# A change to a kernel

A Trainium2 kernel in raw Bass. Each change is traced through the code before it is run; then its result is given, and at the end why.

## The inputs

From the reference program:

~~~python
D_MODEL = 1024
BATCH = 1
SEQ = 512
DEPTH = 1
DEC_BATCH = 1
DEC_SEQ = 64
PAST_LEN = 256
CHUNK = 64
GLA_HEADS = 4
GLA_DK = 64
GLA_DV = 128
GLA_LOWRANK = 16
GLA_TAU = 16.0
GLA_BLOCK = 16
ATT_HEADS = 8
ATT_KV_HEADS = 2
ATT_HD = 64
IDX_HEADS = 4
IDX_DIM = 64
TOPK_MAX = 256
D_FF = 2816
EPS = 1e-6
GLA_QK = GLA_HEADS * GLA_DK
GLA_V = GLA_HEADS * GLA_DV
ATT_Q = ATT_HEADS * ATT_HD
ATT_KV = ATT_KV_HEADS * ATT_HD
MIX_WIDTH = GLA_V + ATT_Q
IN_WIDTH = 2 * GLA_QK + GLA_V + GLA_LOWRANK + GLA_V + ATT_Q + 2 * ATT_KV + IDX_HEADS * IDX_DIM + IDX_DIM + IDX_HEADS
kernel_name = 'hybrid_gla_dsa_macaron_stream_step'
_drawn_inputs = setup_inputs
def setup_inputs(seed: int = 0) -> dict:
    key = jax.random.key(seed)
    ks = iter(jax.random.split(key, 40))
    f32 = jnp.float32
    def nrm(shape, scale):
        return jax.random.normal(next(ks), shape, f32) * scale
    def gain(shape):
        return 1.0 + 0.02 * jax.random.normal(next(ks), shape, f32)
    D = D_MODEL
    return {
        'x_prompt': nrm((BATCH, SEQ, D), 1.0),
        'x_sample': nrm((DEC_BATCH, DEC_SEQ, D), 1.0),
        'c_prompt': nrm((BATCH, D), 1.0),
        'c_sample': nrm((DEC_BATCH, D), 1.0),
        'cache_k': nrm((DEPTH, DEC_BATCH, PAST_LEN, ATT_KV_HEADS, ATT_HD), 1.0),
        'cache_v': nrm((DEPTH, DEC_BATCH, PAST_LEN, ATT_KV_HEADS, ATT_HD), 1.0),
        'cache_idx_k': nrm((DEPTH, DEC_BATCH, PAST_LEN, IDX_DIM), 1.0),
        'state_gla': nrm((DEPTH, DEC_BATCH, GLA_HEADS, GLA_DK, GLA_DV), 0.5),
        'w_ada': nrm((DEPTH, D, 9 * D), 0.5 * D ** -0.5),
        'b_ada': nrm((DEPTH, 9 * D), 0.02),
        'g_ffn1': gain((DEPTH, D)),
        'w1_gate': nrm((DEPTH, D, D_FF), D ** -0.5),
        'w1_up': nrm((DEPTH, D, D_FF), D ** -0.5),
        'w1_down': nrm((DEPTH, D_FF, D), D_FF ** -0.5),
        'g_mix': gain((DEPTH, D)),
        'w_in': nrm((DEPTH, D, IN_WIDTH), D ** -0.5),
        'w_a2': nrm((DEPTH, GLA_LOWRANK, GLA_QK), GLA_LOWRANK ** -0.5),
        'b_a': nrm((DEPTH, GLA_QK), 0.1),
        'g_gla': gain((DEPTH, GLA_DV)),
        'g_q': gain((DEPTH, ATT_HD)),
        'g_k': gain((DEPTH, ATT_HD)),
        'w_out': nrm((DEPTH, MIX_WIDTH, D), MIX_WIDTH ** -0.5),
        'g_ffn2': gain((DEPTH, D)),
        'w2_gate': nrm((DEPTH, D, D_FF), D ** -0.5),
        'w2_up': nrm((DEPTH, D, D_FF), D ** -0.5),
        'w2_down': nrm((DEPTH, D_FF, D), D_FF ** -0.5),
        'g_out': gain((DEPTH, D)),
    }
def setup_inputs(seed=0):
    import zlib
    import numpy as np
    out = dict(_drawn_inputs(seed))
    spreads = {}
    factors = {'cache_k': 23.844,
     'state_gla': 3.783,
     'g_ffn1': 8.0,
     'g_gla': 179.603,
     'g_q': 200.0,
     'g_k': 25.048,
     'g_ffn2': 22.531,
     'g_out': 21.742,
     'cache_v': 8.0,
     'cache_idx_k': 6.005}
    for name, (base, spread) in spreads.items():
        noise = np.random.default_rng([zlib.crc32(name.encode()), seed]).standard_normal(out[name].shape)
        drawn = base * np.exp(spread * noise) if base else spread * noise
        out[name] = __import__('jax').numpy.asarray(drawn.astype(out[name].dtype))
    for name, factor in factors.items():
        out[name] = (out[name] * factor).astype(out[name].dtype)
    return out
~~~

## The kernel

This version passes the check below. Parts that the changes do not touch are left out, as marked.

~~~python
from contextlib import ExitStack
import numpy as np
import concourse.bass as bass
from concourse import mybir
ALU = mybir.AluOpType
ACT = mybir.ActivationFunctionType
F32 = mybir.dt.float32
F32R = mybir.dt.float32r
I32 = mybir.dt.int32
P = 128
D = 1024
KD = D // P
# ... lines 13 to 16 left out
T = NPROMPT + NSAMPLE
HALF = T // 2
# ... lines 19 to 49 left out
def program(nc, I, O):
    with ExitStack() as ctx:
# ... lines 52 to 60 left out
        gains = place("gains", [P, 4, KD])
        scalars = place("scalars", [P, 8])
        from_shift = gains[:, 0, 0:4].rearrange("p (j s) -> p j s", j=2)
# ... lines 64 to 67 left out
        rstd = place("rstd", [P, T])
# ... lines 69 to 116 left out
        after = at[0]
# ... lines 118 to 149 left out
        aux = ctx.enter_context(nc.psum_tensor("aux", [P, 4, 512], F32))
        def sem(name):
            return ctx.enter_context(nc.semaphore(name))
        def accumulator(b):
            return acc[:, 2 * b:2 * b + 2, 0:HALF]
        def wide(b):
            return aux[:, 2 * b:2 * b + 2, 0:HALF]
# ... lines 157 to 160 left out
        unused_products = aux[:, 2:4, :]
# ... lines 162 to 168 left out
        def halves(ap):
            return ap.rearrange("p (a n) -> p a n", a=2)
        small_in, x_in, mixer_in = sem("small_in"), sem("x_in"), sem("mixer_in")
        units_in = [sem(f"units_in{n}") for n in range(KD)]
        cond_in, cond_row_in, row_made, row_kept, last_square = (
            sem(n) for n in ("cond_in", "cond_row_in", "row_made", "row_kept", "last_square"))
        raw_in = [sem(f"raw_in{n}") for n in range(2)]
        ada_in = [sem(f"ada_in{n}") for n in range(2)]
        rounded, split, used = sem("rounded"), sem("split"), sem("used")
        cond_ready, cond_all_ready, start_sum, ada_step, ada_kept = (
            sem(n) for n in ("cond_ready", "cond_all_ready", "start_sum", "ada_step", "ada_kept"))
        mod_ready, shift_ready = sem("mod_ready"), sem("shift_ready")
        shift_column, xs_rounded, xs_ready, late_used, late_out = (
            sem(n) for n in ("shift_column", "xs_rounded", "xs_ready", "late_used", "late_out"))
        consts_ready, sq_ready, sumsq_ready, ss_ready, rms_ready, rstd_ready, scaled, shifted, h_ready = (
            sem(n) for n in ("consts_ready", "sq_ready", "sumsq_ready", "ss_ready", "rms_ready", "rstd_ready",
                             "scaled", "shifted", "h_ready"))
        silu_ready, g_full, g_rounded, g_ready, x_part, x_added, square_made = (
            sem(n) for n in ("silu_ready", "g_full", "g_rounded", "g_ready", "x_part", "x_added", "square_made"))
        z_ready, mix_rounded, mix_ready = sem("z_ready"), sem("mix_rounded"), sem("mix_ready")
        iw_made, iw_ready, logit_made, relu_ready, logit_used = (
            sem(n) for n in ("iw_made", "iw_ready", "logit_made", "relu_ready", "logit_used"))
        top_found, top_taken = sem("top_found"), sem("top_taken")
        za_made, log_ready, decay_ready, exp_ready, gla_in_ready = (
            sem(n) for n in ("za_made", "log_ready", "decay_ready", "exp_ready", "gla_in_ready"))
        qk_sq, qk_ss, qk_rms, qk_rstd, qk_wide, qk_ready, keys_joined = (
            sem(n) for n in ("qk_sq", "qk_ss", "qk_rms", "qk_rstd", "qk_wide", "qk_ready", "keys_joined"))
        v_turned, v_ready = sem("v_turned"), sem("v_ready")
        v_made, v_kept, k_made, tok_ready, block_ready, attn_even, attn_made, attn_ready, u_made, s_ready, inter_made, o_ready, s_first = (
            sem(n) for n in ("v_made", "v_kept", "k_made", "tok_ready", "block_ready", "attn_even", "attn_made", "attn_ready", "u_made",
                             "s_ready", "inter_made", "o_ready", "s_first"))
        o_within, attn_zero, q_zero, q_apart = sem("o_within"), sem("attn_zero"), sem("q_zero"), sem("q_apart")
        gla_sq, gla_ss, gla_rms, gla_rstd, gla_wide, gla_scaled, gla_done = (
            sem(n) for n in ("gla_sq", "gla_ss", "gla_rms", "gla_rstd", "gla_wide", "gla_scaled", "gla_done"))
        s_made, s_biased, p_exp, pT_made, pT_ready, pv_made, att_ready = (
            sem(n) for n in ("s_made", "s_biased", "p_exp", "pT_made", "pT_ready", "pv_made", "att_ready"))
        inverse_ready, inverse_turned, inverse_kept = (
            sem(n) for n in ("inverse_ready", "inverse_turned", "inverse_kept"))
        y_ready, y_gained, y_pool_ready = sem("y_ready"), sem("y_gained"), sem("y_pool_ready")
        Y_POOL, Y_VECTOR = (1, 3, 6), (0, 2, 4, 5, 7)
        stored, y_stored = sem("stored"), sem("y_stored")
        act_step, vec_step = sem("act_step"), sem("vec_step")
        FFN1, DOWN1, Z0, WOUT, FFN2, DOWN2 = np.cumsum([0, 2 * NF, 4 * KD, NZ, KD, 2 * NF]).tolist()
        SLOTS = len(TILES) * HEADS
        STEPS = T // GBLOCK
        PAIRS = SLOTS // 2
        BESIDE_Z = 12
        FIRST_UNIT = 14
        MIX_ORDER = (4, 5, 6, 7, 0, 1, 2, 3)
        def gla_steps(p):
            return list(range(5 * (p - BESIDE_Z), 5 * (p - BESIDE_Z) + 5)) if p < PAIRS else []
        def addition_place(n):
            return acc[:, 1 + n // 2 % 2 * 2, 2 * P * (n % 2):2 * P * (n % 2 + 1)]
        def pair_of(unit, quarter):
            place_in_order = 4 * (unit - FIRST_UNIT) + quarter - 4
            return (place_in_order // 2, place_in_order % 2) if place_in_order >= 0 else (-1, place_in_order % 2)
        def tile_of(p):
            return ATTENTION_ORDER[p // PER_KV]
        def turned_group(p):
            return (p - 5) // PER_KV if p >= 5 and (p - 5) % PER_KV == 0 else None
        def state_slot(n):
            return (n + n // (NPROMPT // GBLOCK)) % 9
        def first_free(n):
            return n - 7 + n // (NPROMPT // GBLOCK)
        block = ctx.enter_context(nc.Block())
        @block.sync
        def _(sp):
            def load(u, slot, source, nk=KD):
                sp.wait_ge(split, u + 1)
                sp.dma_start(raw[:, slot, 0:nk, :], source.rearrange("p (k n) -> p k n", k=nk)).then_inc(raw_in[slot], 16)
            def load_pair(p):
                for j in range(2):
                    sp.wait_ge(ada_step, p * 4 + (2 * j - 2 + SPARE))
                    sp.dma_start(ada[:, j, :], I["w_ada_rows"][p * 2 + j]).then_inc(ada_in[j], 16)
            def load_ffn(n, first, down_first):
                w_gate, w_up, w_down = I[f"w{n}_gate"], I[f"w{n}_up"], I[f"w{n}_down"]
                with sp.Fori(1 if n == 1 else 0, NF) as f:
# ... lines 246 to 268 left out
            sp.dma_start(gains[:, :, :], I["gains"]).then_inc(small_in, 16)
# ... lines 270 to 303 left out
            for k in range(KD):
                if k in Y_POOL:
                    sp.wait_ge(y_pool_ready, Y_POOL.index(k) + 1)
                else:
                    sp.wait_ge(y_ready, Y_VECTOR.index(k) + 1)
# ... lines 309 to 312 left out
        def _(pool):
# ... lines 314 to 334 left out
                with pool.Fori(0, count // 2) as i:
                    for s in range(2):
                        low_half(i * 2 + (first + s), s)
            for s in range(2):
                low_half(s, s)
            ahead(FFN1, DOWN1, KD)
            paired(Z0 + 2, NZ - 2)
            pool.wait_ge(gla_in_ready, 2)
            pool.wait_ge(split, Z0 + NZ + CREDIT)
            for r in range(2):
                if r:
                    pool.wait_ge(q_zero, 1)
                rows = slice(GLA_DK * (1 - r), GLA_DK * (2 - r))
                pool.memset(q_half[rows, :, r, :], 0.0).then_inc(q_zero, 1)
            pool.wait_ge(q_zero, 2)
            paired(Z0 + NZ, 2)
            pool.wait_ge(z_ready, NZ + SPARE)
            pool.wait_ge(split, WOUT + 2 + CREDIT)
            pool.memset(attn[:, :, :, :], 0.0).then_inc(attn_zero, 1)
            pool.wait_ge(attn_zero, 1)
            pool.wait_ge(mixer_in, MIXER_LOADS)
            for i, (t0, nt, _, _) in enumerate(TILES):
                for half in range(nt // (4 * GBLOCK)):
                    blocks = slice(4 * half, 4 * half + 4)
                    pool.wait_ge(tok_ready, i + 1)
                    if i:
                        pool.wait_ge(u_made, 4 * i - 2 + 2 * half)
                    pool.tensor_tensor(
                        k_block[0:nt, blocks, :],
                        k_tok[0:nt, :].rearrange("p (o n) -> p o n", o=1).to_broadcast([nt, 4, 2 * P]),
                        c("block", nt)[:, blocks].rearrange("p (n o) -> p n o", o=1).to_broadcast([nt, 4, 2 * P]),
                        ALU.mult).then_inc(block_ready, 1)
            paired(WOUT + 2, KD)
            ahead(FFN2, DOWN2, 0)
# ... lines 369 to 375 stand in the diff
            for s in (z_ready, silu_ready):
                act.sem_inc(s, SPARE)
            def settle(ins):
                steps[0] += 1
                ins.then_inc(act_step, 1)
                act.wait_ge(act_step, steps[0])
            def round_unit(n, u, slot, nk=KD):
                act.wait_ge(raw_in[slot], n)
                act.wait_ge(used, u + 1)
                act.activation(w_hi[:, slot, 0:nk, :], raw[:, slot, 0:nk, :], ACT.Copy).then_inc(rounded, 1)
            def round_next(u, slot, nk=KD):
                round_unit(16 * (u // 2 + 1), u, slot, nk)
            def rms(n):
                for half in range(2):
                    act.wait_ge(ss_ready, 2 * n + half + 1)
                    act.activation(rstd[:, HALF * half:HALF * (half + 1)], aux[:, half, 0:HALF], ACT.Sqrt, bias=eps,
                                   scale=1.0 / D).then_inc(rms_ready, 1)
            def unnormed(n, d):
                act.wait_ge(mod_ready, n)
                act.wait_ge(x_added, KD * (n - 1) + d + 1 + SPARE)
                for sample, cols in enumerate((slice(0, NPROMPT), slice(NPROMPT, T))):
                    ins = act.activation(h_hi[:, d, cols], x[:, d, cols], ACT.Copy, scale=mod[:, KD * (3 * n + 1) + d, sample:sample + 1])
                ins.then_inc(xs_rounded, 1)
            def last_squares(n):
                act.wait_ge(x_added, KD * n + SPARE)
                act.wait_ge(sumsq_ready, (KD - 1) * (n + 1) - 1 + SPARE)
                for half in range(2):
                    cols = slice(HALF * half, HALF * (half + 1))
                    act.activation(tmp_b[:, 1, cols], x[:, KD - 1, cols], ACT.Square).then_inc(last_square, 1)
            def norm(n, shift_at):
                act.preload_act_table(ACT.Sqrt)
                if n:
                    last_squares(n)
                    unnormed(n, KD - 1)
# ... lines 410 to 413 left out
                for k in range(KD):
                    if n == 0 and k % 2 == 0:
                        act.wait_ge(row_made, k // 2 + 1)
                        act.activation(start_row[0:2, k // 2 % 2, :], aux[0:2, 2 + k // 2 % 2, :], ACT.Copy).then_inc(row_kept, 1)
# ... lines 418 to 432 left out
            def ffn(n, first, down_first, next_size):
                done = NF * (n - 1)
                def silu(f):
                    act.wait_ge(used, f * 2 + (first + 1 + CREDIT))
                    act.wait_ge(g_full, f + (done + SPARE))
                    act.activation(halves(tmp_a[:, 0, :]), accumulator(0), ACT.Silu).then_inc(silu_ready, 1)
# ... lines 439 to 444 left out
                def silu_beside():
                    act.wait_ge(used, first + 3 + CREDIT)
                    act.wait_ge(g_full, 1 + (done + SPARE))
                    act.activation(halves(tmp_a[:, 0, :]), wide(0), ACT.Silu).then_inc(silu_ready, 1)
# ... lines 449 to 480 left out
            for k in range(KD):
# ... lines 482 to 486 left out
                else:
                    for half in range(2):
                        cols = slice(HALF * half, HALF * (half + 1))
# ... lines 490 to 500 left out
            def kept_beside(j):
                act.wait_ge(used, Z0 + 2 + j + 1 + CREDIT)
                act.activation(halves(z[:, 2 + j, :]), wide(j), ACT.Copy).then_inc(z_ready, 1)
            def index_weights():
                act.wait_ge(iw_made, 1)
                act.activation(iw[:, 0:3, :], aux[:, 0, 0:96].rearrange("p (i n) -> p i n", i=3), ACT.Copy,
                               scale=(IDX_HEADS * HD) ** -0.5)
                act.activation(iw[0:NSAMPLE, 3, :], aux[0:NSAMPLE, 0, 96:128], ACT.Copy,
                               scale=(IDX_HEADS * HD) ** -0.5).then_inc(iw_ready, 1)
            def positive_logits(m):
# ... lines 511 to 514 left out
                act.activation(tmp_a[0:nq, m % 2, 0:nk], aux[0:nq, 1 + m % 3, 0:nk], ACT.Relu).then_inc(relu_ready, 1)
            def log_decay():
                for j in range(2):
                    act.wait_ge(za_made, j + 1)
                    ins = act.activation(halves(exp_q[:, j, :]), wide(j), ACT.Identity, bias=b_a[:, j:j + 1])
# ... lines 520 to 534 left out
            def values_by_token():
                act.wait_ge(v_turned, 1)
                act.activation(v_prompt[:, :, :], aux[:, 0, :].rearrange("p (i n) -> p i n", i=4), ACT.Copy).then_inc(v_ready, 1)
                act.activation(v_sample[0:NSAMPLE, 2, :], aux[0:NSAMPLE, 1, 0:P], ACT.Copy).then_inc(v_ready, 1)
            def qk_root():
                act.wait_ge(qk_ss, 5)
                act.activation(halves(rstd[0:10, :]), aux[0:10, 2:4, 0:HALF], ACT.Sqrt, bias=eps[0:10, :],
                               scale=1.0 / HD).then_inc(qk_rms, 1)
            def queries_apart():
                act.wait_ge(gla_in_ready, 2)
                for r in range(2):
                    rows = slice(GLA_DK * r, GLA_DK * (r + 1))
                    act.activation(q_half[rows, :, r, :], z[rows, GQ:GQ + 2, :], ACT.Copy).then_inc(q_apart, 1)
# ... lines 548 to 557 left out
            def turned(m):
# ... lines 559 to 563 left out
                src = aux[:, 3, :].rearrange("p (n q) -> p n q", n=4)
                if rest:
                    act.activation(probs_t[0:rest, m % 4, full, 0:nq], src[0:rest, full, 0:nq], ACT.Copy)
                act.activation(probs_t[:, m % 4, 0:full, 0:nq], src[:, 0:full, 0:nq], ACT.Copy).then_inc(pT_ready, 1)
            def inverse_copied(g):
# ... lines 569 to 572 left out
                act.activation(inverse_t[:, :, 0:nq], aux[:, 3, :].rearrange("p (r q) -> p r q", r=4)[:, :, 0:nq],
                               ACT.Copy).then_inc(inverse_kept, 1)
# ... lines 575 to 615 left out
            for u in range(4, NZ):
# ... lines 617 to 620 left out
                act.activation(halves(z[:, u, :]), accumulator(u % 2),
                               ACT.Silu if GR <= u < GR + 4 else ACT.Copy).then_inc(z_ready, 1)
                between(u, 3)
            def kept_values(i):
# ... lines 625 to 628 left out
                act.activation(v_tok[0:nt, i % 2, :], acc[0:nt, 0, :], ACT.Copy).then_inc(v_kept, 1)
            def kept_keys(i):
# ... lines 631 to 634 left out
                act.activation(k_tok[0:nt, :], acc[0:nt, 0, 0:2 * P], ACT.Copy).then_inc(tok_ready, 1)
            def gla_out(i):
                t0, nt, _, _ = TILES[i]
                act.wait_ge(inter_made, min(8 * (i + 1), STEPS))
                act.activation(z[:, GV:GV + 4, t0:t0 + nt], acc[:, 2, :].rearrange("p (h n) -> p h n", h=4)[:, :, 0:nt],
                               ACT.Copy).then_inc(o_ready, 1)
# ... lines 641 to 652 left out
            def gla_root(t):
                t0, nt, _, _ = TILES[t]
                sums_of = acc[0:4, 0, 0:nt] if t < SAMPLE else aux[0:4, 0, 0:nt]
                act.wait_ge(gla_ss, t + 1)
                act.activation(rstd[0:4, t0:t0 + nt], sums_of, ACT.Sqrt, bias=eps[0:4, :], scale=1.0 / GLA_DV).then_inc(gla_rms, 1)
            kept_values(0)
            for p in range(BESIDE_Z, PAIRS + 2):
                steps_here = gla_steps(p)
                if p == BESIDE_Z:
                    pair_begun(p)
                    kept_keys(0)
                    pair_ended(p)
                    for n in steps_here:
                        gla_step(n)
                else:
                    for q in range(5):
                        if q == 0:
                            pair_begun(p)
                        if q == 2:
                            pair_ended(p)
                        for n in steps_here[q:q + 1]:
                            gla_step(n)
            act.wait_ge(att_ready, len(TILES))
            for k in range(4, KD):
                act.activation(mix_hi(k), z[:, AQ + k - 4, :], ACT.Copy).then_inc(mix_rounded, 1)
            act.wait_ge(gla_done, len(TILES))
            for k in range(GLA_HEADS):
                act.activation(mix_hi(k), z[:, GV + k, :], ACT.Copy).then_inc(mix_rounded, 1)
            for d in range(KD):
                round_next(WOUT + 2 + d, d % 2)
                if d < KD - 1:
                    unnormed(2, d)
            norm(2, 6 * KD)
            ffn(2, FFN2, DOWN2, 0)
            act.preload_act_table(ACT.Sqrt)
            rms(3)
            for k in Y_POOL:
                act.activation(y[:, k, :], x[:, k, :], ACT.Copy, scale=gains[:, 3, k:k + 1]).then_inc(y_gained, 1)
        @block.tensor
        def _(pe):
            pe.sem_inc(used, CREDIT)
            def product(u, slot, b, operand_hi, operand_lo, ks, first=True, last=True):
                pe.wait_ge(split, u + (1 + CREDIT))
                for n, k in enumerate(ks):
                    for m, (w, a) in enumerate(((w_hi, operand_hi), (w_hi, operand_lo), (w_lo, operand_hi))):
                        for half in range(2):
                            ins = pe.matmul(acc[:, 2 * b + half, 0:HALF], w[:, slot, n, :],
                                            a(k)[:, HALF * half:HALF * (half + 1)],
                                            start=first and n == 0 and m == 0, stop=last and n == len(ks) - 1 and m == 2)
                ins.then_inc(used, 1)
            def product_pair(u, arrived, before, hi, lo, place=acc, order=tuple(range(KD))):
                for step in range(KD + LAG):
                    for b, at_k in ((0, step), (1, step - LAG)):
                        if not 0 <= at_k < KD:
                            continue
                        if at_k == 0:
                            pe.wait_ge(split, u + b + 1 + CREDIT)
                        if b == 0:
                            pe.wait_ge(arrived, before + at_k + 1)
                        k = order[at_k]
                        for m, (w, a) in enumerate(((w_hi, hi), (w_hi, lo), (w_lo, hi))):
                            for half in range(2):
                                ins = pe.matmul(place[:, 2 * b + half, 0:HALF], w[:, b, k, :], a(k)[:, HALF * half:HALF * (half + 1)],
                                                start=at_k == 0 and m == 0, stop=at_k == KD - 1 and m == 2)
                        if at_k == KD - 1:
                            ins.then_inc(used, 1)
            def unnormed_pair(n, u):
                for step in range(KD + LAG):
                    for b, k in ((0, step), (1, step - LAG)):
                        if not 0 <= k < KD:
                            continue
                        if k == 0:
                            pe.wait_ge(split, u + b + 1 + CREDIT)
                            pe.wait_ge(x_added, KD * n - 1 + b + SPARE)
                            pe.wait_ge(shift_column, n)
                        if b == 0:
                            pe.wait_ge(xs_ready, KD * (n - 1) + k + 1)
                        for m, (w, a) in enumerate(((w_hi, h_hi), (w_hi, h_lo), (w_lo, h_hi))):
                            for half, cols in enumerate((slice(0, HALF), slice(HALF, T + 2))):
                                ins = pe.matmul(acc[:, 2 * b + half, 0:HALF + 2 * half], w[:, b, k, :], a[:, k, cols],
# ... lines 733 to 739 left out
            def mean_square(n):
                pe.wait_ge(sumsq_ready, (KD - 1) * (n + 1) + SPARE)
                for half in range(2):
                    pe.matmul(aux[:, half, 0:HALF], ones[:, :], sumsq[:, HALF * half:HALF * (half + 1)],
                              start=True, stop=False)
                for half in range(2):
                    pe.wait_ge(last_square, 2 * n + 1 + half)
                    pe.matmul(aux[:, half, 0:HALF], ones[:, :], tmp_b[:, 1, HALF * half:HALF * (half + 1)],
                              start=False, stop=True).then_inc(ss_ready, 1)
            def ffn(n, first, down_first):
# ... lines 750 to 760 left out
                else:
                    unnormed_pair(2, first)
                    product_pair(first + 2, h_ready, 2 * KD, tokens(h_hi), tokens(h_lo), aux)
# ... lines 764 to 781 left out
            def start_columns(n):
# ... lines 783 to 787 left out
                for u in range(4):
                    ins = pe.transpose(aux[:, n % 2, 2 * u:2 * u + 2], start_row[0:2, n % 2, P * u:P * u + P], start_ident[:, :])
                ins.then_inc(start_sum, 1)
            pe.wait_ge(cond_ready, 1)
            for n in range(KD // 2):
                if n >= 2:
                    pe.wait_ge(row_kept, n - 1)
                for k in range(KD):
                    if k % (KD // 2) == 0:
                        pe.wait_ge(units_in[2 * n + k // (KD // 2)], 16)
                    ins = pe.matmul(aux[0:2, 2 + n % 2, :], scond[:, k, :], ada_units[:, n, k, :],
# ... lines 799 to 807 left out
            product_pair(Z0 + 2, h_ready, KD, tokens(h_hi), tokens(h_lo), aux)
            def index_weights():
                pe.wait_ge(z_ready, 4 + SPARE)
                pe.wait_ge(mixer_in, MIXER_LOADS)
                for n, (t0, nq, _, _) in enumerate(TILES[1:]):
                    ins = pe.transpose(aux[0:nq, 0, 32 * n:32 * n + 32], z[0:32, GA, t0:t0 + nq], ident[0:32, 0:32])
                ins.then_inc(iw_made, 1)
            def logits(m):
# ... lines 816 to 823 left out
                pe.matmul(aux[0:nq, 1 + m % 3, 0:nk], z[rows, IQ + h // 2, t0:t0 + nq], keys,
                          start=True, stop=True).then_inc(logit_made, 1)
            def decay_inputs(j):
                pe.wait_ge(relu_ready, 4 * IDX_HEADS)
                for half in range(2):
                    ins = pe.matmul(aux[:, 2 * j + half, 0:HALF], w_a2[:, P * j:P * j + P],
                                    z[0:LOWRANK, GA, HALF * half:HALF * (half + 1)], start=True, stop=True)
                ins.then_inc(za_made, 1)
            def values_by_token():
                pe.wait_ge(z_ready, AV + 1 + SPARE)
                pe.wait_ge(log_ready, 1)
                for i in range(4):
                    pe.transpose(aux[:, 0, P * i:P * i + P], z[:, AV, P * i:P * i + P], ident)
                pe.transpose(aux[0:NSAMPLE, 1, 0:P], z[:, AV, NPROMPT:T], ident).then_inc(v_turned, 1)
            def qk_sums():
                for j in range(5):
                    pe.wait_ge(qk_sq, j + 1)
                    for half in range(2):
                        ins = pe.matmul(aux[0:10, 2 + half, 0:HALF], qk_sum[:, j, :],
                                        qk_square(j)[:, HALF * half:HALF * (half + 1)], start=(j == 0), stop=(j == 4))
                    ins.then_inc(qk_ss, 1)
            def qk_spread_out(j):
# ... lines 846 to 849 left out
                for half in range(2):
                    ins = pe.matmul(aux[:, 2 * (j % 2) + half, 0:HALF], qk_spread[0:10, j, :],
                                    rstd[0:10, HALF * half:HALF * (half + 1)], start=True, stop=True)
                ins.then_inc(qk_wide, 1)
            def pair_scores(p):
# ... lines 855 to 862 left out
                for kv in range(KV_HEADS):
                    rows = slice(HD * kv, HD * kv + HD)
                    keys = kT_sample[rows, :] if ti == SAMPLE else z[rows, AK, 0:nk]
                    pe.matmul(aux[0:nq, kv, 0:nk], z[rows, AQ + r, t0:t0 + nq], keys, start=True, stop=True).then_inc(s_made, 1)
            def turn(m):
# ... lines 868 to 873 left out
                for n in range(-(-nk // P)):
                    w = min(P, nk - P * n)
                    ins = pe.transpose(aux[0:w, 3, P * n:P * n + nq], prob(m)[0:nq, P * n:P * n + w], ident[0:nq, 0:nq])
                ins.then_inc(pT_made, 1)
            def weigh(p):
# ... lines 879 to 885 left out
                for n in range(last + 1):
                    w = min(P, nk - P * n)
                    for kv in range(KV_HEADS):
                        rows = slice(HD * kv, HD * kv + HD)
                        ins = pe.matmul(aux[rows, 2, P * r:P * r + nq], v[0:w, n, rows], probs_t[0:w, (2 * p + kv) % 4, n, 0:nq],
                                        start=(n == 0), stop=(n == last), skip_group_check=True)
                ins.then_inc(pv_made, 1)
            def turn_inverse(g):
# ... lines 894 to 896 left out
                for r in range(PER_KV):
                    ins = pe.transpose(aux[:, 3, P * r:P * r + nq], inverse_row[0:nq, r, :, :].rearrange("p k d -> p (k d)"),
# ... lines 899 to 936 left out
            for u in range(4, NZ):
# ... lines 938 to 942 left out
                for q in range(4):
                    for k in (2 * q, 2 * q + 1):
                        for m, (w, a) in enumerate(((w_hi, h_hi), (w_hi, h_lo), (w_lo, h_hi))):
                            for half in range(2):
                                ins = pe.matmul(acc[:, 2 * (u % 2) + half, 0:HALF], w[:, u % 2, k, :],
                                                a[:, k, HALF * half:HALF * (half + 1)],
# ... lines 949 to 1020 left out
            def tile_mean_square(i):
# ... lines 1022 to 1030 left out
                sums_of = acc[0:4, 0, 0:nt] if i < SAMPLE else aux[0:4, 0, 0:nt]
# ... lines 1032 to 1035 left out
            def gla_spread_out(i):
# ... lines 1037 to 1041 left out
                else:
                    pe.wait_ge(s_biased, SLOTS)
                    out = aux[:, 1 if i == 3 else 0, :]
                for h in range(GLA_HEADS):
                    ins = pe.matmul(out[:, P * h:P * h + nt], gla_spread[0:4, h, :], rstd[0:4, t0:t0 + nt], start=True, stop=True)
# ... lines 1047 to 1090 left out
                            gla_step(n)
                if p == PAIRS:
                    gla_spread_out(3)
            gla_spread_out(SAMPLE)
            pe.wait_ge(gla_scaled, 3)
            pe.wait_ge(gla_rms, 4)
            pe.wait_ge(attn_ready, len(TILES))
            pe.wait_ge(o_ready, len(TILES))
            pe.wait_ge(s_ready, STEPS)
            product_pair(WOUT, mix_ready, 0, mix_hi, mix_lo, acc, MIX_ORDER)
            with pe.Fori(1, KD // 2) as i:
                for j in range(2):
                    pe.wait_ge(x_added, i * 2 + (KD + j - 1 + SPARE))
                    product(i * 2 + (WOUT + j), j, j, mix_hi, mix_lo, range(KD))
            ffn(2, FFN2, DOWN2)
        @block.vector
        def _(vec):
            steps = [0]
            for s in (x_added, g_full, g_ready, ada_step, ada_kept, sumsq_ready):
                vec.sem_inc(s, SPARE)
            def mark(ins):
                steps[0] += 1
                ins.then_inc(vec_step, 1)
                return steps[0]
            def settle(ins):
                vec.wait_ge(vec_step, mark(ins))
            def modulate(n, scale_at):
                wide = gains[:, n, :].rearrange("p (k o) -> p k o", o=1).to_broadcast([P, KD, 2])
                scales = mod[:, scale_at:scale_at + KD, :]
                vec.scalar_tensor_tensor(scales, scales, 1.0, wide, ALU.add, ALU.mult).then_inc(mod_ready, 1)
                vec.wait_ge(mod_ready, n)
            def half_gate(gate_at):
                gates = mod[:, gate_at:gate_at + KD, :]
                settle(vec.tensor_scalar(gates, gates, 0.5, None, ALU.mult))
            def norm_rstd(n):
# ... lines 1126 to 1132 stand in the diff
                    vec.wait_ge(h_ready, KD * n + k - 2)
                for s, cols in enumerate((slice(0, NPROMPT), slice(NPROMPT, T))):
                    ins = vec.scalar_tensor_tensor(scaled_x[k % 3][:, cols], x[:, k, cols], mod[:, KD * (3 * n + 1) + k, s:s + 1],
                                                   rstd[:, cols], ALU.mult, ALU.mult)
                ins.then_inc(scaled, 1)
            def low_tile(n, k, shift_at):
                vec.wait_ge(shifted, KD * n + k + 1)
                for s, cols in enumerate((slice(0, NPROMPT), slice(NPROMPT, T))):
                    ins = vec.scalar_tensor_tensor(h_lo[:, k, cols], scaled_x[k % 3][:, cols],
                                                   mod[:, shift_at + k, s:s + 1], h_hi[:, k, cols].bitcast(F32),
                                                   ALU.add, ALU.subtract)
                ins.then_inc(h_ready, 1)
            def norm(n, shift_at):
                for k in range(KD + 1):
                    if k < KD:
                        scaled_tile(n, k)
                    if k:
                        low_tile(n, k - 1, shift_at)
            def unnormed_low(n, d):
                vec.wait_ge(xs_rounded, KD * (n - 1) + d + 1)
                for sample, cols in enumerate((slice(0, NPROMPT), slice(NPROMPT, T))):
                    ins = vec.scalar_tensor_tensor(h_lo[:, d, cols], x[:, d, cols], mod[:, KD * (3 * n + 1) + d, sample:sample + 1],
                                                   h_hi[:, d, cols].bitcast(F32), ALU.mult, ALU.subtract)
                ins.then_inc(xs_ready, 1)
            def shift_columns(shift_at):
                shifts = mod[:, shift_at:shift_at + KD, :]
                settle(vec.tensor_copy(h_hi[:, :, T:T + 2], shifts))
                vec.tensor_tensor(h_lo[:, :, T:T + 2], shifts, h_hi[:, :, T:T + 2].bitcast(F32), ALU.subtract).then_inc(shift_column, 1)
            def late(j, made, out):
                vec.wait_ge(used, made)
                vec.tensor_tensor(halves(out), accumulator(j), halves(rstd[:, :]), ALU.mult)
                vec.tensor_copy(from_shift[:, j, :], acc[:, 2 * j + 1, HALF:HALF + 2]).then_inc(late_out, 1)
            def pair(p):
                vec.wait_ge(ada_kept, p + SPARE)
                for j in range(2):
                    vec.wait_ge(ada_in[j], p * 16 + 16)
                    for s in range(2):
                        vec.wait_ge(ada_step, p * 4 + (2 * j + s + SPARE))
                        vec.tensor_tensor_reduce(unused_products, halves(ada[:, j, :]), halves(cond_all[:, s, :]), 1.0, 0.0,
                                                 ALU.mult, ALU.add, ada_part[:, 2 * j + s:2 * j + s + 1]).then_inc(ada_step, 1)
# ... lines 1173 to 1175 left out
            def add_out(d, b, count, made, squared, gate_at, last_chunk=False):
                vec.wait_ge(used, made)
                a = accumulator(b)
                for lo, hi, s, last in ((0, HALF, 0, 0), (HALF, NPROMPT, 0, 0), (NPROMPT, T, 1, 1)):
                    part = a[:, lo // HALF, lo % HALF:lo % HALF + hi - lo]
                    xs = x[:, bass.ds(d, 1), lo:hi].rearrange("p o n -> p (o n)")
                    gs = mod[:, bass.ds(d + gate_at, 1), s:s + 1].rearrange("p o n -> p (o n)")
                    ins = vec.scalar_tensor_tensor(xs, part, gs, xs, ALU.mult, ALU.add)
# ... lines 1184 to 1191 left out
                if last_chunk:
                    for half in range(2):
                        xs = x[:, d, HALF * half:HALF * (half + 1)]
                        vec.tensor_tensor(tmp_b[:, b, HALF * half:HALF * (half + 1)], xs, xs, ALU.mult).then_inc(last_square, 1)
                    return
                xs = x[:, bass.ds(d, 1), :].rearrange("p o n -> p (o n)")
                vec.tensor_tensor(tmp_b[:, b, :], xs, xs, ALU.mult).then_inc(square_made, 1)
# ... lines 1199 to 1203 left out
            def ffn(n, added):
                down_first = DOWN1 if n == 1 else DOWN2
                done = NF * (n - 1)
                def hidden(f, up=accumulator(1)):
# ... lines 1208 to 1212 left out
                    vec.tensor_tensor(halves(tmp_a[:, 1, :]), halves(tmp_a[:, 0, :]), up, ALU.mult).then_inc(g_full, 1)
                    rounded_hidden(f)
                def hidden_late():
# ... lines 1216 to 1220 left out
                    for sample, cols in enumerate((slice(0, NPROMPT), slice(NPROMPT, T))):
                        ins = vec.scalar_tensor_tensor(tmp_a[:, 1, cols], tmp_a[:, 1, cols], from_shift[:, 1, sample:sample + 1],
                                                       tmp_a[:, 0, cols], ALU.add, ALU.mult)
# ... lines 1224 to 1232 left out
                if n == 2:
                    hidden_late()
                    hidden(1, wide(1))
# ... lines 1236 to 1260 left out
            def start_mod(n):
# ... lines 1262 to 1264 left out
                added = mark(vec.tensor_tensor(mod[:, scales, :], mod[:, scales, :],
                                               aux[:, n % 2, 0:4].rearrange("p (u s) -> p u s", s=2), ALU.add))
                vec.tensor_tensor(mod[:, units, :], mod[:, units, :],
                                  aux[:, n % 2, 4:8].rearrange("p (u s) -> p u s", s=2), ALU.add).then_inc(shift_ready, 1)
                vec.wait_ge(vec_step, added)
                wide = gains[:, 0, units].rearrange("p (k o) -> p k o", o=1).to_broadcast([P, 2, 2])
                settle(vec.scalar_tensor_tensor(mod[:, scales, :], mod[:, scales, :], 1.0, wide, ALU.add, ALU.mult))
# ... lines 1272 to 1297 left out
            for m in range(4 * IDX_HEADS):
# ... lines 1299 to 1302 left out
                if h == 0:
                    ins = vec.tensor_scalar(score[0:nq, n, 0:nk], tmp_a[0:nq, m % 2, 0:nk], weight, None, ALU.mult)
                else:
                    vec.wait_ge(logit_used, m)
                    ins = vec.scalar_tensor_tensor(score[0:nq, n, 0:nk], tmp_a[0:nq, m % 2, 0:nk], weight,
                                                   score[0:nq, n, 0:nk], ALU.mult, ALU.add)
# ... lines 1309 to 1335 left out
            for j in range(2):
                settle(vec.tensor_tensor_scan(decay[:, j, :], c("carry"), exp_q[:, j, :], 0.0, ALU.mult, ALU.add))
# ... lines 1338 to 1349 left out
            for j, n in enumerate(tiles):
                vec.tensor_tensor(qk_square(j), z[:, n, :], z[:, n, :], ALU.mult).then_inc(qk_sq, 1)
            first_rounds(3)
            vec.wait_ge(qk_rms, 1)
            settle(vec.reciprocal(rstd[0:10, :], rstd[0:10, :]))
            vec.sem_inc(qk_rstd, 1)
            settle(vec.tensor_scalar(gain_sloped, c("slope"), gain_q, None, ALU.mult))
            for j, n in enumerate(tiles):
                vec.wait_ge(qk_wide, j + 1)
                vec.scalar_tensor_tensor(halves(z[:, n, :]), halves(z[:, n, :]), gain_k if j == 0 else gain_sloped[:, j - 1:j],
                                         wide(j % 2), ALU.mult, ALU.mult).then_inc(qk_ready, 1)
            vec.wait_ge(qk_ready, 5)
            vec.tensor_copy(kT_sample[:, PAST:LSAMPLE], z[:, AK, NPROMPT:T]).then_inc(keys_joined, 1)
            def gla_inputs():
                vec.wait_ge(exp_ready, 4)
                vec.wait_ge(z_ready, GV + SPARE)
                for j in range(2):
                    mark(vec.scalar_tensor_tensor(z[:, GQ + j, :], z[:, GQ + j, :], GLA_DK ** -0.5, exp_q[:, j, :], ALU.mult, ALU.mult))
                    mark(vec.tensor_tensor(k_dec[:, j, :], z[:, GK + j, :], exp_k[:, j, :], ALU.mult))
                    vec.wait_ge(vec_step, steps[0])
                    vec.tensor_tensor(z[:, GK + j, :], z[:, GK + j, :], exp_end[:, j, :], ALU.mult).then_inc(gla_in_ready, 1)
# ... lines 1371 to 1374 left out
            def selection(i):
# ... lines 1376 to 1378 left out
                settle(vec.tensor_scalar(score[0:nq, i - 1, 0:nk], score[0:nq, i - 1, 0:nk], 0.5 * (INADMISSIBLE + TAKEN), FAR,
                                         ALU.is_gt, ALU.mult))
# ... lines 1381 to 1390 left out
            def new_state(n):
# ... lines 1392 to 1401 left out
                for j in range(2):
                    ins = vec.scalar_tensor_tensor(state[:, j, new, :], state[:, j, old, :], etot[:, j, n:n + 1],
                                                   addition_place(n)[:, P * j:P * j + P], ALU.mult, ALU.add)
# ... lines 1405 to 1419 left out
            def tile_squares(i):
                t0, nt, _, _ = TILES[i]
                vec.wait_ge(o_ready, i + 1)
                vec.tensor_tensor(q_half[:, :, :, t0:t0 + nt].rearrange("p j r n -> p (j r) n"), z[:, GV:GV + 4, t0:t0 + nt],
                                  z[:, GV:GV + 4, t0:t0 + nt], ALU.mult).then_inc(gla_sq, 1)
            def gla_inverse(t):
                t0, nt, _, _ = TILES[t]
                vec.wait_ge(gla_rms, t + 1)
                vec.reciprocal(rstd[0:4, t0:t0 + nt], rstd[0:4, t0:t0 + nt]).then_inc(gla_rstd, 1)
            def gla_finish(t):
                t0, nt, _, _ = TILES[t]
                wide_root = acc[:, 0, :] if t < 3 else aux[:, 1 if t == 3 else 0, :]
                o = z[:, GV:GV + 4, t0:t0 + nt]
                vec.wait_ge(gla_wide, t + 1)
                vec.scalar_tensor_tensor(o, o, gain_gla, wide_root.rearrange("p (h n) -> p h n", h=4)[:, :, 0:nt],
                                         ALU.mult, ALU.mult).then_inc(gla_scaled, 1)
                vec.wait_ge(gla_scaled, t + 1)
                vec.tensor_tensor(o, o, z[:, GR:GR + 4, t0:t0 + nt], ALU.mult).then_inc(gla_done, 1)
            def far_scores(m):
# ... lines 1439 to 1444 left out
                vec.tensor_tensor_reduce(prob(m)[0:nq, 0:nk], aux[0:nq, kv, 0:nk], far, 2.0 ** -(PER_KV * kv + r + 1), FARTHEST,
                                         ALU.add, ALU.min, least[0:nq, m % 4:m % 4 + 1]).then_inc(s_biased, 1)
            def inverse_rows(g):
# ... lines 1448 to 1451 left out
                settle(vec.reciprocal(inverse[0:nq, :], sums[0:nq, g % 2, :]))
# ... lines 1453 to 1456 left out
            def attended(g):
# ... lines 1458 to 1460 left out
                vec.tensor_tensor(z[:, AQ:AQ + 4, t0:t0 + nq], aux[:, 2, :].rearrange("p (r q) -> p r q", r=4)[:, :, 0:nq],
                                  inverse_t[:, :, 0:nq], ALU.mult).then_inc(att_ready, 1)
# ... lines 1463 to 1489 left out
                for q in range(5):
                    if q < 2 and BESIDE_Z < p < PAIRS:
                        far_scores(2 * p + q)
                    if q == 2 and p % PER_KV == 0:
                        inverse_rows(p // PER_KV - 1)
                    if q == 3 and (p - 5) % PER_KV == 0 and p < PAIRS:
                        attended((p - 5) // PER_KV)
                    for n in steps_here[q:q + 1]:
                        gla_step(n)
                if p == BESIDE_Z:
                    selection(3)
            gla_inverse(SAMPLE)
            gla_finish(3)
            attended(4)
            for at_k, k in enumerate(MIX_ORDER):
                source = z[:, GV + k, :] if k < 4 else z[:, AQ + k - 4, :]
                if at_k == 4:
                    gla_finish(SAMPLE)
                vec.wait_ge(mix_rounded, at_k + 1)
                if at_k >= 4:
                    vec.wait_ge(mix_ready, 4)
                vec.tensor_tensor(mix_lo(k), source, mix_hi(k).bitcast(F32), ALU.subtract).then_inc(mix_ready, 1)
            modulate(2, 7 * KD)
            shift_columns(6 * KD)
            zero_sumsq()
            def mixed_chunk(i, j, last=False):
                add_out(i * 2 + j, j, i * 2 + (KD + j), i * 2 + (WOUT + j + 1 + CREDIT), i * 2 + (2 * (KD - 1) + j),
                        5 * KD, last)
            for i in range(KD // 2):
                for j in range(2):
                    mixed_chunk(i, j, i == KD // 2 - 1 and j == 1)
                    unnormed_low(2, 2 * i + j)
            norm_rstd(2)
            norm(2, 6 * KD)
            vec.wait_ge(stored, 16 * 5)
            ffn(2, 2 * KD)
# ... lines 1526 to 1532 stand in the diff
    def put(name, value, rows=P):
        a, w = CONST_AT[name]
        out[0:rows, a:a + w] = np.asarray(value, np.float32).reshape(rows, w)
    put("ident", np.eye(P))
    put("causal", (p[:, None] // GBLOCK == p[None, :] // GBLOCK) & (p[:, None] <= p[None, :]))
    put("block", p[:, None] // GBLOCK == np.arange(8)[None, :])
    put("carry", np.tile(np.arange(T) % GBLOCK != 0, (P, 1)))
    put("dist", np.abs(np.arange(512)[None, :] - 384 - p[:, None]))
    row = np.arange(10)
    tile = np.arange(5)
    belongs = row[None, None, :] == 2 * tile[None, :, None] + p[:, None, None] // HD
    put("qk_sum", belongs)
    put("qk_spread", belongs.transpose(2, 1, 0), 10)
    head = np.arange(4)
    own = np.broadcast_to(head[None, :, None] == head[None, None, :], (P, 4, 4))
    put("gla_sum", own)
    put("gla_spread", own.transpose(2, 1, 0), 4)
    slot_head = PER_KV * (p[:, None] // HD) + np.arange(PER_KV)[None, :]
    put("slope", -(2.0 ** (slot_head + 1)) * HD ** -0.5)
    return out
INPUTS = {
    "x": (P, KD, T), "cond": (P, KD, 2), "cond_row": (1, 2 * D), "b_ada": (P, 9 * KD, 2), "gains": (P, 4, KD), "small": (P, 6), "const": (P, NCONST),
    "w_ada_units": (KD // 2, P, KD, 4 * P), "w_ada_rows": (7 * KD, P, D), "w_in": (NZ, P, D), "w_a2": (LOWRANK, 2 * P),
    "w_out": (KD, P, D), "w1_gate": (NF, P, D), "w1_up": (NF, P, D), "w1_down": (KD, P, DFF),
    "w2_gate": (NF, P, D), "w2_up": (NF, P, D), "w2_down": (KD, P, DFF),
    "cache_kT": (P, PAST), "cache_ikT": (P, PAST), "cache_v": (P, 2, P), "state": (P, 2, GLA_DV),
}
OUTPUTS = {"yT": (P, KD, T), "kT": (P, T), "vT": (P, T), "ikT": (HD, T), "state_prompt": (P, 2, GLA_DV),
           "state_sample": (P, 2, GLA_DV)}
def laid_out(v):
    v = {n: np.asarray(a) for n, a in v.items()}
    def units(w):
        k, n = w.shape
        return w.reshape(k // P, P, n // P, P).transpose(2, 1, 0, 3).reshape(n // P, P, k)
# ... lines 1567 to 1575 left out
    out["gains"] = np.stack([by_partition(v[n][0]) for n in ("g_ffn1", "g_mix", "g_ffn2", "g_out")], axis=1)
# ... lines 1577 to 1616 left out
~~~

## The check

Each version is built for the chip and then run in the instruction-level simulator with its race detector on. The run must end, and the outputs must be finite and agree with the reference within bounds. A version can fail by a data race, a semaphore race, a deadlock, NaN or inf, wrong values, a read of memory that it has not written, or a refusal by the build. The simulator fills memory that was never written with NaN and refuses most reads of bytes that still belong to an earlier tile.

## Change 1, to the kernel above

~~~diff
--- before.py
+++ after.py
@@ -369,7 +369,7 @@
             pool.wait_ge(rstd_ready, 8)
             for n, k in enumerate(Y_POOL):
                 pool.wait_ge(y_gained, n + 1)
-                pool.tensor_tensor(y[:, k, :], y[:, k, :], rstd[:, :], ALU.mult).then_inc(y_pool_ready, 1)
+                pool.tensor_tensor(halves(y[:, k, :]), halves(y[:, k, :]), wide(1), ALU.mult).then_inc(y_pool_ready, 1)
         @block.scalar
         def _(act):
             steps = [0]
@@ -1126,7 +1126,7 @@
                 for half in range(2):
                     vec.wait_ge(rms_ready, 2 * n + half + 1)
                     part = rstd[:, HALF * half:HALF * (half + 1)]
-                    vec.reciprocal(part, part).then_inc(rstd_ready, 1)
+                    vec.reciprocal(part if n < 3 else aux[:, 2 + half, 0:HALF], part).then_inc(rstd_ready, 1)
             def scaled_tile(n, k):
                 vec.wait_ge(rstd_ready, 2 * n + 2)
                 if k >= 3:
@@ -1526,7 +1526,8 @@
             norm_rstd(3)
             vec.wait_ge(rstd_ready, 8)
             for k in Y_VECTOR:
-                vec.scalar_tensor_tensor(y[:, k, :], x[:, k, :], gains[:, 3, k:k + 1], rstd[:, :], ALU.mult, ALU.mult).then_inc(y_ready, 1)
+                vec.scalar_tensor_tensor(halves(y[:, k, :]), halves(x[:, k, :]), gains[:, 3, k:k + 1], wide(1),
+                                         ALU.mult, ALU.mult).then_inc(y_ready, 1)
 def constants():
     p = np.arange(P)
     out = np.zeros((P, NCONST), np.float32)
~~~

### Trace

1. The diff, hunk by hunk.
 - Hunk 1, `@block.gpsimd` tail: the three Y_POOL products now take `wide(1)` in place of `rstd[:, :]`, with `y` viewed through `halves`. `wide(1)` is `aux[:, 2:4, 0:HALF]`, which is PSUM.
 - Hunk 2, `norm_rstd`: for n = 3 the reciprocal writes `aux[:, 2 + half, 0:HALF]`, PSUM banks 2 and 3 of `aux`; it still reads `rstd`.
 - Hunk 3, vector tail: the five Y_VECTOR products read `wide(1)`, with `y` and `x` through `halves`.

2. Shapes. T = NPROMPT + NSAMPLE = 512 + 64 = 576, so HALF = 288. `halves(y[:, k, :])` is [P, 2, 288], and `wide(1)` is [P, 2, 288] with a bank step of 512 fp32. Each half occupies 1152 bytes of a 2048-byte bank. The shapes agree in all three hunks.

3. Who writes the moved bytes? `norm_rstd(3)` with half 0 writes `aux[:, 2, 0:288]`, and half 1 writes `aux[:, 3, 0:288]`. Each is preceded by `vec.wait_ge(rms_ready, 2 * n + half + 1)`, values 7 and 8. Together they cover all 576 columns. `norm_rstd(2)` keeps writing `rstd`, so the earlier normalisations keep their source. The write is fp32 by VectorE into PSUM, which the Trainium skill's PSUM page allows for 4-byte dtypes.

4. Could banks 2 and 3 of `aux` still be in use at that time? `wide(1)` last served the ffn's second pair: `hidden(1, wide(1))` on vector, after a `product_pair(first + 2, ..., aux)` on tensor. The vector read precedes `norm_rstd(3)` in program order, and the down projection depends on the hidden values. `mean_square` writes only `aux[:, half, 0:HALF]`, banks 0 and 1. The scalar reads in `rms` are also `aux[:, half, ...]`, banks 0 and 1. `unused_products = aux[:, 2:4, :]` is written by vector's own ada pairs; those products feed modulation values needed before the final outputs. No printed late access to banks 2 and 3 competes with the new write.

5. Vector reads after vector writes. `vec.wait_ge(rstd_ready, 8)` stands between the second reciprocal and the first Y_VECTOR product. The count is two per norm, four norms, 8 in all, so both writes are complete. In the product, `x` and `y` are SBUF and `wide(1)` is the only PSUM tensor input; `gains[:, 3, k:k + 1]` is a pointer scalar in SBUF. The limit of one PSUM tensor input holds.

6. The pool's product. The lines are `pool.wait_ge(rstd_ready, 8)`, then `pool.wait_ge(y_gained, n + 1)`, then `pool.tensor_tensor(halves(y[:, k, :]), halves(y[:, k, :]), wide(1), ALU.mult)`. Ordering after the producers is sound: `rstd_ready` at 8 follows the two new writes, and `y_gained` at 1, 2, 3 follows the scalar copies for k = 1, 3, 6. Is the operand legal for the engine? `wide(1)` is a view of `aux`, declared by `nc.psum_tensor("aux", [P, 4, 512], F32)`. The Trainium skill's PSUM page says GpSimd has no PSUM port for reading or writing, and that any GpSimd op with a PSUM operand fails the compiler back end's verifier.
 Is `wide` perhaps rebound to something in SBUF here? The printed rebindings of `wide` are local to `modulate` and `start_mod` on vector, and the pool block's printed lines define none. Pool's printed code elsewhere touches `q_half`, `attn`, `k_block`, `k_tok` and `c("block", nt)`, and no `aux`. The name resolves to the outer `def wide(b)`. This operand is in PSUM on all three trips.

7. Could a run-time fault come earlier? Pool and vector would both read banks 2 and 3 at once, but the product is refused before any instruction executes. The values would be the same reciprocals, so no numeric fault competes either.

8. Weighing. The write in `norm_rstd` and the vector reads look ordered and legal. The GpSimd read of PSUM is illegal on every schedule, being a property of the instruction rather than of its timing. The forecast is that the build refuses the kernel at the pool's `tensor_tensor` with `wide(1)`.

Verdict before the run: the build refuses it (chance of passing: 2 in 100).

### Result

The version was refused by the build.

~~~text
ValueError: I-814 (InstTensorTensor): ins[1], tensor 'aux', is in PSUM, which the Pool engine (nc.gpsimd) cannot read or write, and the compiler refuses it. Issue this instruction on nc.vector or nc.scalar, or give it a tensor in SBUF
  line 1608, in kernel: program(nc, given, made)
  line 312, in program: @block.gpsimd
  line 372, in _: pool.tensor_tensor(halves(y[:, k, :]), halves(y[:, k, :]), wide(1), ALU.mult).then_inc(y_pool_ready, 1)
~~~

## Trying a fix

Step 6 found it: `ins[1]`, tensor 'aux', is the `wide(1)` of line 372, issued on Pool, which has no PSUM access. These three products need an engine that reaches PSUM; issuing them on vector keeps the reciprocal in banks 2 and 3, without a second SBUF copy.

~~~diff
--- before.py
+++ after.py
@@ -367,8 +367,4 @@
             paired(WOUT + 2, KD)
             ahead(FFN2, DOWN2, 0)
-            pool.wait_ge(rstd_ready, 8)
-            for n, k in enumerate(Y_POOL):
-                pool.wait_ge(y_gained, n + 1)
-                pool.tensor_tensor(halves(y[:, k, :]), halves(y[:, k, :]), wide(1), ALU.mult).then_inc(y_pool_ready, 1)
         @block.scalar
         def _(act):
@@ -1529,4 +1525,7 @@
                 vec.scalar_tensor_tensor(halves(y[:, k, :]), halves(x[:, k, :]), gains[:, 3, k:k + 1], wide(1),
                                          ALU.mult, ALU.mult).then_inc(y_ready, 1)
+            for n, k in enumerate(Y_POOL):
+                vec.wait_ge(y_gained, n + 1)
+                vec.tensor_tensor(halves(y[:, k, :]), halves(y[:, k, :]), wide(1), ALU.mult).then_inc(y_pool_ready, 1)
 def constants():
     p = np.arange(P)
~~~

No Pool instruction takes `aux` any more, and each vector product has one PSUM input. Vector already waits for `rstd_ready` at 8, and `y_gained` still orders scalar's copies first. `y_pool_ready` still reaches 3, so sync's waits end; scalar's copies wait for none of these products, so no cycle arises. The remaining risk is a late use of `aux` banks 2 and 3 in left-out lines, which seems unlikely. Chance of passing: 88 in 100.

The patched version passed the check.

The run confirms that the three products are accepted on vector and that the outputs agree, with the PSUM reciprocal of the other two hunks in place; neither hunk was tested alone, and the patched version was not run on a chip. The patch cures the fault. All eight final products now stand in vector's queue.

## Why change 1 failed

The rule is that GpSimd can neither read nor write PSUM; it stands in the message and in the Trainium skill's PSUM page. It belongs to the operand, so waits play no part. Before the change these lines were safe because the pool product read `rstd[:, :]`, placed in SBUF, and only engines with a PSUM port used `aux`.

On a chip. The build refuses this version, so no program exists and nothing reaches a chip.

The trace in hindsight. The forecast was right. Step 6 decided it, and it holds. The refusal itself settled nothing of the ordering in steps 4 and 5. The patched version keeps the PSUM write and the vector reads as the change made them, and it passed, which bears out that ordering in the simulator. Step 4 had rested partly on left-out lines of `ffn`. Step 7's remark on Pool and vector reading the same banks at once was not run, since in the patched version vector issues all these products.

To carry over. When a change moves a shared intermediate from SBUF to PSUM, list every engine that reads or writes it and resolve helper names such as `wide(1)` to their tensor; an instruction on GpSimd must keep its operand in SBUF or move to an engine that reaches PSUM.
